# A change to a kernel

A Trainium2 kernel in Tile for eight cores. Each change is traced through the code before it is run; then its result is given, and at the end why.

## The inputs

From the reference program:

~~~python
D_MODEL = 1024
BATCH = 1
SEQ = 2048
DEPTH = 1
N_MIXERS = 2
D_RNN = 1280
LRU_BLOCKS = 16
LRU_BLOCK_W = D_RNN // LRU_BLOCKS
CONV_W = 4
LRU_C = 8.0
N_HEADS = 16
N_KV_HEADS = 4
HEAD_DIM = 64
GROUP = N_HEADS // N_KV_HEADS
WINDOW = 128
ATT_BLOCK = WINDOW
Q_DIM = N_HEADS * HEAD_DIM
KV_DIM = N_KV_HEADS * HEAD_DIM
QKV_DIM = Q_DIM + 2 * KV_DIM
N_GROUPS = 4
EXPERTS_PER_GROUP = 8
N_EXPERTS = N_GROUPS * EXPERTS_PER_GROUP
TOP_K = 2
D_EXPERT = 512
MOE_BLOCK = 128
ALPHA = (2 * DEPTH) ** 0.25
BETA = (8 * DEPTH) ** -0.25
LN_EPS = 1e-5
N_REC_LAYERS = (DEPTH + N_MIXERS - 1) // N_MIXERS
N_ATT_LAYERS = DEPTH // N_MIXERS
kernel_name = 'hybrid_rglru_swa_sink_alibi_hmoe'
~~~

The reference program's inputs, by name, type and shape, before any split over the cores:

~~~text
x: bfloat16 [1, 2048, 1024]
rec_w_in: bfloat16 [1, 1024, 2560]
rec_conv_w: bfloat16 [1, 4, 1280]
rec_conv_b: bfloat16 [1, 1280]
rec_w_r: bfloat16 [1, 16, 80, 80]
rec_b_r: bfloat16 [1, 1280]
rec_w_i: bfloat16 [1, 16, 80, 80]
rec_b_i: bfloat16 [1, 1280]
rec_lambda: bfloat16 [1, 1280]
rec_w_out: bfloat16 [1, 1280, 1024]
att_w_qkv: bfloat16 [0, 1024, 1536]
att_sinks: bfloat16 [0, 16]
att_w_o: bfloat16 [0, 1024, 1024]
moe_w_group: bfloat16 [1, 1024, 4]
moe_b_group: bfloat16 [1, 4]
moe_w_expert: bfloat16 [1, 1024, 32]
moe_b_expert: bfloat16 [1, 32]
moe_w1: bfloat16 [1, 32, 1024, 512]
moe_w3: bfloat16 [1, 32, 1024, 512]
moe_w2: bfloat16 [1, 32, 512, 1024]
ln_g: bfloat16 [1, 2, 1024]
ln_b: bfloat16 [1, 2, 1024]
~~~

## The kernel

This version passes the check below. Parts that the changes do not touch are left out, as marked.

~~~python
import concourse.bass as bass
from concourse import mybir
from concourse.masks import make_identity
from concourse.libnrt import PhysicalAddress, get_dma_mask_from_physical, logical_to_physical_core_id
ACT = mybir.ActivationFunctionType
ALU = mybir.AluOpType
AX = mybir.AxisListType
BF = mybir.dt.bfloat16
F32 = mybir.dt.float32
U32 = mybir.dt.uint32
I32 = mybir.dt.int32
RG = [list(range(8))]
# ... lines 13 to 15 left out
NM = 10
NK = 8
T = 256
CAP = 224
CORES = ("core_a", "core_b", "hbm")
def input_shard_spec():
    return {
        "moe_w1": (None, CORES, None, None),
        "moe_w3": (None, CORES, None, None),
        "moe_w2": (None, CORES, None, None),
    }
def kernel(tc, ins, outs):
    nc = tc.nc
    out = outs[0]
    pid = nc.partition_id()
    v, s, g, te = nc.vector, nc.scalar, nc.gpsimd, nc.tensor
    import contextlib
    with contextlib.ExitStack() as ctx:
        E = ctx.enter_context
        dp = E(tc.tile_pool(name="dram", bufs=1, space=bass.MemoryType.DRAM))
        pp = E(tc.tile_pool(name="psum", bufs=8, space=bass.MemoryType.PSUM))
        cp = E(tc.sbuf_pool(name="const", bufs=1))
        wk = E(tc.sbuf_pool(name="work", bufs=2))
        bp = E(tc.sbuf_pool(name="big", bufs=1))
        def B(name, shape, dt, kb, bufs=1):
            return bp.tile(shape, dt, name=name, offset=int(kb * 1024), bufs=bufs)
        def ps(shape, dt=F32):
# ... lines 43 to 50 stand in the diff
        tri = cp.tile([128, 128], BF, name="tri")
        trm = cp.tile([128, 128], BF, name="trm")
        ones = cp.tile([128, 128], BF, name="ones")
        wr = cp.tile([128, NK, 36], BF, name="wr")
        brow = cp.tile([1, 36], BF, name="brow")
        prm = cp.tile([128, 80], F32, name="prm")
        p1 = tc.sbuf_pool(name="p1", bufs=1)
        P1 = p1.__enter__()
        winx = B("winx", [128, NK, 1280], BF, 0)
        wing = B("wing", [128, NK, 1280], BF, 20)
        w1 = [B(f"w1_{e}", [128, NK, 512], BF, 40 + 8 * e) for e in range(4)]
        wout = B("wout", [128, NM, 1024], BF, 72)
        bd = B("bd", [128, 2, NM, 384], BF, 92)
        wri = B("wri", [80, 2, 16, 80], BF, 117)
# ... lines 65 to 71 stand in the diff
        for i in range(9):
            te.matmul(wps[:], warm[:, 0:128], warm[:], start=True, stop=True)
        xs = ins["x"]
        for t in range(2):
            nc.sync.dma_start(out=x_own[:, t], in_=xs[0, bass.ds(pid * T + t * 128, 128), :])
        hoff = (pid * T + 2045) % 2048
        nc.scalar.dma_start(out=praw[0:40, :], in_=ins["rec_conv_w"][0].rearrange("k (m p) -> (k m) p", p=128))
        nc.scalar.dma_start(out=praw[40:50, :], in_=ins["rec_conv_b"][0].rearrange("(m p) -> m p", p=128))
        nc.scalar.dma_start(out=praw[50:60, :], in_=ins["rec_lambda"][0].rearrange("(m p) -> m p", p=128))
        nc.scalar.dma_start(out=xh[:], in_=xs[0, bass.ds(hoff, 3), :])
        wsrc = ins["rec_w_in"][0].rearrange("(k p) c -> p k c", p=128)
        nc.sync.dma_start(out=winx[:, :, 0:256], in_=wsrc[:, :, 1280:1536])
        nc.sync.dma_start(out=wri[:, 0], in_=ins["rec_w_r"][0].rearrange("n k j -> k n j"))
        nc.sync.dma_start(out=wri[:, 1], in_=ins["rec_w_i"][0].rearrange("n k j -> k n j"))
        nc.sync.dma_start(out=winx[:, :, 256:640], in_=wsrc[:, :, 1536:1920])
        for i, nm in enumerate(["rec_b_r", "rec_b_i"]):
            nc.scalar.dma_start(out=praw[60 + 10 * i:70 + 10 * i, :], in_=ins[nm][0].rearrange("(m p) -> m p", p=128))
        nc.sync.dma_start(out=winx[:, :, 640:896], in_=wsrc[:, :, 1920:2176])
        nc.sync.dma_start(out=winx[:, :, 896:1280], in_=wsrc[:, :, 2176:2560])
        nc.sync.dma_start(out=wing[:, :, 0:640], in_=wsrc[:, :, 0:640])
        nc.sync.dma_start(out=wing[:, :, 640:1280], in_=wsrc[:, :, 640:1280])
        nc.sync.dma_start(out=wout[:], in_=ins["rec_w_out"][0].rearrange("(m p) c -> p m c", p=128))
        nc.sync.dma_start(out=wr[:, :, 0:4], in_=ins["moe_w_group"][0].rearrange("(k p) c -> p k c", p=128))
        nc.sync.dma_start(out=wr[:, :, 4:36], in_=ins["moe_w_expert"][0].rearrange("(k p) c -> p k c", p=128))
        nc.sync.dma_start(out=brow[:, 0:4], in_=ins["moe_b_group"][0:1, :])
        nc.sync.dma_start(out=brow[:, 4:36], in_=ins["moe_b_expert"][0:1, :])
# ... lines 98 to 103 stand in the diff
        t16 = cp.tile([128, 16], F32, name="t16")
        v.memset(t16[:, 0:8], 1.0)
        v.memset(t16[:, 8:16], 0.0)
        m8 = cp.tile([128, 8], F32, name="m8")
        v.tensor_copy(m8[:], t16[:, bass.ds(8 - pid, 8)])
        hm = cp.tile([128, 1], F32, name="hm")
        v.tensor_copy(hm[:], m8[:, 0:1])
        xT = B("xT", [128, NK, T + 3], BF, 122)
        for t in range(2):
            px = ps([128, NK, 128], BF)
            for k in range(NK):
                te.transpose(px[:, k, :], x_own[:, t, k * 128:(k + 1) * 128], idn[:])
            v.tensor_copy(xT[:, :, 3 + t * 128:3 + (t + 1) * 128], px[:])
        pt = ps([128, 60], BF)
        te.transpose(pt[:], praw[0:60, :], idn[0:60, 0:60])
        v.tensor_copy(prm[:, 0:60], pt[:])
        lam = prm[:, 50:60]
        sp1 = P1.tile([128, 10], F32, name="sp1")
        sp2 = P1.tile([128, 10], F32, name="sp2")
        c1h = P1.tile([128, 10], F32, name="c1h")
        c256 = P1.tile([128, 10], F32, name="c256")
# ... lines 125 to 129 left out
        v.tensor_scalar(c1h[:], sp2[:], -4.0, 0.0, ALU.mult, ALU.add)
        v.tensor_scalar(c256[:], sp2[:], -4.0 * T, 0.0, ALU.mult, ALU.add)
        ph = ps([128, NK, 4], BF)
        for k in range(NK):
            te.transpose(ph[:, k, 0:3], xh[:, k * 128:(k + 1) * 128], idn[0:3, 0:3])
        v.tensor_scalar(xT[:, :, 0:3], ph[:, :, 0:3], hm[:], None, ALU.mult)
        cw = lambda k, m: prm[:, k * 10 + m:k * 10 + m + 1]
        cb = lambda m: prm[:, 40 + m:41 + m]
        for lo in range(0, NM, 2):
            g.memset(bd[:, :, lo:lo + 2, :], 0.0)
        xr = B("xr", [128, NM, T + 3], BF, 126.5)
        xc = B("xc", [128, NM, T], BF, 132)
        aa = B("aa", [128, NM, T], F32, 137)
        uu = B("uu", [128, NM, T], F32, 147)
        gx = B("gx", [128, NM, T], BF, 157)
        gt = B("gt", [128, NM, T], BF, 162)
        hh = B("hh", [128, NM, T], BF, 167)
# ... lines 147 to 205 left out
        man = tc.manual_schedule(engines={mybir.EngineType.PE, mybir.EngineType.Activation})
# ... lines 207 to 209 left out
        for m in range(NM + 3):
# ... lines 211 to 213 left out
            if m < NM:
                do_xr(m)
            if m + 2 < NM:
# ... lines 217 to 219 left out
            if 0 <= m - 1 < NM:
                do_conv(m - 1)
            if 0 <= m - 3 < NM:
# ... lines 223 to 225 left out
        at = P1.tile([128, NM], F32, name="at")
# ... lines 227 to 231 left out
        call = B("call", [128, 8, 2 * NM], F32, 117)
        with tc.collective(replica_groups=RG, shared_outs=[call[:]], sems=1) as cc:
            inc = cc.remote_dma_broadcast_einops(call[:], carry[:].rearrange("p a m -> p (a m)"), remote_sem=cc.sems[0], repeat="R p f -> S p R f")
            cc.wait_inc(cc.sems[0], inc, acquire=[call[:]])
        for m in range(NM):
            pq = ps([128, T])
            for k in range(NK):
                te.matmul(pq[:], wing[:, k, m * 128:(m + 1) * 128], xT[:, k, :][:, 3:T + 3], start=(k == 0), stop=(k == NK - 1))
            s.activation(gt[:, m, :], pq[:], ACT.Gelu_apprx_tanh)
        man.__exit__(None, None, None)
        g.memset(ones[:], 1.0)
        g.memset(tri[:], 0.0)
        g.affine_select(out=tri[:], in_=tri[:], compare_op=ALU.is_ge, fill=1.0, base=0, pattern=[[-1, 128]], channel_multiplier=1)
        g.tensor_scalar(trm[:], tri[:], -1.0, None, ALU.add)
        it8 = cp.tile([128, 8], F32, name="it8")
        g.iota(it8[:], pattern=[[1, 8]], base=0, channel_multiplier=0, allow_small_or_imprecise_dtypes=True)
        thr8 = cp.tile([128, 8], F32, name="thr8")
        g.iota(thr8[:], pattern=[[4, 8]], base=0, channel_multiplier=0, allow_small_or_imprecise_dtypes=True)
# ... lines 250 to 266 stand in the diff
        for i, nm in enumerate(["ln_g", "ln_b"]):
            nc.sync.dma_start(out=gb0[:, i, :], in_=ins[nm][0, 0].partition_broadcast(128))
        w3 = [B(f"w3_{e}", [128, NK, 512], BF, 8 * e) for e in range(4)]
        w3src = lambda e: ins["moe_w3"][0, e].rearrange("(k p) f -> p k f", p=128)
        ca = P1.tile([128, NM, 8], F32, name="ca")
        ch = P1.tile([128, NM, 8], F32, name="ch")
        co = P1.tile([128, NM, 8], F32, name="co")
        cv = call[:].rearrange("p r (a m) -> p a m r", a=2)
        m8b = m8[:].unsqueeze(1).to_broadcast([128, NM, 8])
# ... lines 276 to 290 stand in the diff
            rs = wk.tile([128, 1], F32, name="rs")
            for h in range(2):
                v.bn_stats(st[:, h, :], zs[h][:])
            v.bn_aggr(mv[:], st[:])
            v.tensor_scalar(rs[:], mv[:, 1:2], EPS, None, ALU.add)
            s.activation(rs[:], rs[:], ACT.Sqrt)
            for h in range(2):
                hs_ = slice(h * 512, (h + 1) * 512)
                v.scalar_tensor_tensor(tmp[:, hs_], zs[h][:], mv[:, 0:1], gb[:, 0, hs_], ALU.subtract, ALU.mult)
            v.reciprocal(rs[:], rs[:])
            for h in range(2):
                hs_ = slice(h * 512, (h + 1) * 512)
                v.scalar_tensor_tensor(dst[:, hs_], tmp[:, hs_], rs[:], gb[:, 1, hs_], ALU.mult, ALU.add)
        def residual(src):
            zs = [ps([128, 512]) for _ in range(2)]
            for h in range(2):
                for w in range(2):
# ... lines 308 to 337 stand in the diff
            gf = wk.tile([128, 1], F32, name="gf")
            pen = wk.tile([128, 4], F32, name="pen")
            le = wk.tile([128, 4, 8], F32, name="le")
# ... lines 341 to 357 stand in the diff
            d = wk.tile([128, 2], F32, name="d")
            e2 = wk.tile([128, 1], F32, name="e2")
            dn = wk.tile([128, 1], F32, name="dn")
            v.tensor_scalar(d[:, 0:1], gm[:, 0:1], -1.0, None, ALU.mult)
            v.tensor_sub(d[:, 1:2], em[:, 1:2], em[:, 0:1])
            s.activation(ge[:], lg[:, 0:4], ACT.Exp, bias=d[:, 0:1], accum_out=gs[:])
            s.activation(e2[:], d[:, 1:2], ACT.Exp)
# ... lines 365 to 603 stand in the diff
~~~

## The check

Each version is built for the chip and then run in the instruction-level simulator with its race detector on. The run must end, and the outputs must be finite and agree with the reference within bounds. A version can fail by a data race, a semaphore race, a deadlock, NaN or inf, wrong values, a read of memory that it has not written, or a refusal by the build. The simulator fills memory that was never written with NaN and refuses most reads of bytes that still belong to an earlier tile. Tile gives a tile its slot at its first write; tiles of one tag take their slots in the order in which the code first writes them, while other ready work may be reordered; a deadlock over slots is found when the kernel is built.

## Change 1, to the kernel above

~~~diff
--- before.py
+++ after.py
@@ -43,8 +43,8 @@
             return pp.tile(shape, dt, tag="ps", name="ps")
         def after(a, b):
             tc.add_manual_dep(a.ins, b.ins.name, mybir.DependencyInfo(mybir.DependencyClass.Sync, mybir.DependencyReason.DATA), reason="issue order")
-        xg = dp.tile([2048, 1024], BF, name="xg")
-        send = dp.tile([1024, 1024], BF, name="send")
+        xg = [dp.tile([1024, 1024], BF, name=f"xg{t}") for t in range(2)]
+        send = [dp.tile([512, 1024], BF, name=f"send{t}") for t in range(2)]
         x_own = cp.tile([128, 2, 1024], BF, name="x_own")
         x1 = cp.tile([128, 2, 1024], BF, name="x1")
         idn = cp.tile([128, 128], BF, name="idn")
@@ -65,7 +65,7 @@
         dg = B("dg", [128, 4, NM, 128], BF, 107)
         xh = B("xh", [3, 1024], BF, 141)
         praw = P1.tile([96, 128], BF, name="praw")
-        warm = P1.tile([128, 512], BF, name="warm")
+        warm = cp.tile([128, 512], BF, name="warm")
         v.memset(warm[:], 0.0)
         make_identity(nc, idn[:])
         wps = ps([128, 512])
@@ -98,6 +98,13 @@
         w1l = lambda e: nc.sync.dma_start(out=w1[e][:], in_=ins["moe_w1"][0, e].rearrange("(k p) f -> p k f", p=128))
         for e in range(3):
             w1l(e)
+        zv = [send[a // 2][(a % 2) * 256:(a % 2) * 256 + 256, :].rearrange("(p t) d -> p (t d)", t=2) for a in range(4)]
+        def zero_rows(a, dep=None):
+            i = nc.sync.dma_start(out=zv[a].rearrange("p (a b) -> p a b", a=4), in_=warm[:].unsqueeze(1).to_broadcast([128, 4, 512]))
+            if dep is not None:
+                after(i, dep)
+        zero_rows(2)
+        zero_rows(3)
         ew = P1.tile([80, 336], BF, name="ew")
         g.memset(ew[:], 0.0)
         g.affine_select(out=ew[:], in_=ew[:], compare_op=ALU.not_equal, fill=1.0, base=128, pattern=[[-1, 336]], channel_multiplier=1)
@@ -250,17 +257,17 @@
         idA = cp.tile([128, 2, 128], BF, name="idA")
         v.tensor_scalar(idA[:, 0, :], idn[:], AHI, None, ALU.mult)
         v.tensor_scalar(idA[:, 1, :], idn[:], ALPHA - AHI, None, ALU.mult)
-        vc = cp.tile([128, 4, 2, 32], BF, name="vc")
-        g.iota(vc[:, :, 0, :], pattern=[[0, 4], [0, 32]], base=0, channel_multiplier=1, allow_small_or_imprecise_dtypes=True)
-        g.iota(vc[:, :, 1, :].rearrange("p j (c k) -> p j c k", k=2), pattern=[[0, 4], [1, 16], [0, 2]], base=0, channel_multiplier=0, allow_small_or_imprecise_dtypes=True)
-        vo = cp.tile([128, 8, 2, 2], BF, name="vo")
-        g.iota(vo[:], pattern=[[1, 8], [8, 2], [0, 2]], base=-16, channel_multiplier=0, allow_small_or_imprecise_dtypes=True)
+        vc = cp.tile([128, 4, 2, 16], BF, name="vc")
+        g.iota(vc[:, :, 0, :], pattern=[[0, 4], [0, 16]], base=0, channel_multiplier=1, allow_small_or_imprecise_dtypes=True)
+        g.iota(vc[:, :, 1, :].rearrange("p j (c k) -> p j c k", k=2), pattern=[[0, 4], [1, 8], [0, 2]], base=0, channel_multiplier=0, allow_small_or_imprecise_dtypes=True)
+        vo = cp.tile([128, 8, 2], BF, name="vo")
+        g.iota(vo[:], pattern=[[1, 8], [0, 2]], base=-8, channel_multiplier=0, allow_small_or_imprecise_dtypes=True)
         nm8 = cp.tile([128, 8], F32, name="nm8")
         v.tensor_scalar(nm8[:], m8[:], -1.0, 1.0, ALU.mult, ALU.add)
         pj = cp.tile([128, 4], F32, name="pj")
         v.tensor_scalar(pj[:], it8[:, 0:4], 0.0, None, ALU.add)
         v.scalar_tensor_tensor(pj[:], it8[:, bass.ds(pid, 1)].to_broadcast([128, 4]), 4.0, pj[:], ALU.mult, ALU.add)
-        scm = cp.tile([128, 4, 16], F32, name="scm")
+        scm = cp.tile([128, 4, 8], F32, name="scm")
         g.memset(scm[:], 1.0)
         g.memset(scm[:, :, 0:1], 0.0)
         gb0 = B("gb0", [128, 2, 1024], BF, 100)
@@ -276,15 +283,12 @@
         nm8b = nm8[:].unsqueeze(1).to_broadcast([128, NM, 8])
         got = v.tensor_tensor(ca[:], cv[:, 0], m8b, ALU.mult)
         after(w1l(3), got)
-        for e in range(2):
+        for e in range(3):
             after(nc.sync.dma_start(out=w3[e][:], in_=w3src(e)), got)
         v.tensor_tensor(ca[:], ca[:], nm8b, ALU.add)
         v.memset(ca[:, :, 0:1], 0.0)
         v.tensor_tensor(ch[:], cv[:, 1], m8b, ALU.mult)
         v.tensor_tensor_scan(co[:].rearrange("p m r -> p (m r)"), ca[:].rearrange("p m r -> p (m r)"), ch[:].rearrange("p m r -> p (m r)"), 0.0, ALU.mult, ALU.add)
-        for m in range(NM):
-            v.tensor_tensor_scan(hh[:, m, :], aa[:, m, :], uu[:, m, :], co[:, m, 7:8], ALU.mult, ALU.add)
-            (v if m % 3 == 2 or m == 9 else g).tensor_tensor(hh[:, m, :], hh[:, m, :], gt[:, m, :], ALU.mult)
         def layer_norm(zs, tmp, dst, gb):
             st = wk.tile([128, 2, 6], F32, name="st")
             mv = wk.tile([128, 2], F32, name="mv")
@@ -308,30 +312,23 @@
                     te.matmul(zs[h][:], idA[:, w, :], src[:, h * 512:(h + 1) * 512], start=(w == 0), stop=False)
             return zs
         z1 = [B(f"z1_{t}", [128, 1024], F32, 92 + 4 * t) for t in range(2)]
-        x1T = B("x1T", [128, NK, T], BF, 139)
-        xgv = xg[:].rearrange("(r t p) d -> t r p d", r=8, t=2)
-        inf = cp.tile([128, 8, 4], F32, name="inf")
-        info = cp.tile([128, 2, 2], F32, name="info")
+        x1T = [B(f"x1T{t}", [128, NK, 128], BF, 139 + 2 * t) for t in range(2)]
+        it128 = cp.tile([128, 128, 16], BF, name="it128")
+        g.iota(it128[:], pattern=[[1, 128], [0, 16]], base=1, channel_multiplier=0, allow_small_or_imprecise_dtypes=True)
+        inf = [cp.tile([128, 8, 2], F32, name=f"inf{t}") for t in range(2)]
+        info = [cp.tile([128, 2], F32, name=f"info{t}") for t in range(2)]
         gate = cp.tile([128, 2, 2], F32, name="gate")
-        rt = []
-        it128 = B("it128", [128, 128, 32], BF, 160)
-        g.iota(it128[:], pattern=[[1, 128], [0, 32]], base=1, channel_multiplier=0, allow_small_or_imprecise_dtypes=True)
-        zs1 = [residual(x_own[:, t, :]) for t in range(2)]
-        def wout_ln(t):
-            for h in range(2):
-                for m in range(NM):
-                    te.matmul(zs1[t][h][:], hh[:, m, t * 128:(t + 1) * 128], wout[:, m, h * 512:(h + 1) * 512], start=False, stop=(m == NM - 1))
-            layer_norm(zs1[t], z1[t], x1[:, t, :], gb0)
+        P2box = []
         def router(t):
             px = ps([128, NK, 128], BF)
             for k in range(NK):
                 te.transpose(px[:, k, :], x1[:, t, k * 128:(k + 1) * 128], idn[:])
-            s.copy(x1T[:, 0:4, t * 128:(t + 1) * 128], px[:, 0:4, :])
-            v.tensor_copy(x1T[:, 4:8, t * 128:(t + 1) * 128], px[:, 4:8, :])
+            s.copy(x1T[t][:, 0:4, :], px[:, 0:4, :])
+            v.tensor_copy(x1T[t][:, 4:8, :], px[:, 4:8, :])
             pl = ps([128, 36])
             te.matmul(pl[:], ones[0:1, :], brow[:], start=True, stop=False)
             for k in range(NK):
-                te.matmul(pl[:], x1T[:, k, t * 128:(t + 1) * 128], wr[:, k, :], start=False, stop=(k == NK - 1))
+                te.matmul(pl[:], x1T[t][:, k, :], wr[:, k, :], start=False, stop=(k == NK - 1))
             lg = wk.tile([128, 8], F32, name="lg")
             gm = wk.tile([128, 8], F32, name="gm")
             gi = wk.tile([128, 8], U32, name="gi")
@@ -341,17 +338,17 @@
             lef = le[:].rearrange("p a b -> p (a b)")
             em = wk.tile([128, 8], F32, name="em")
             ei = wk.tile([128, 8], U32, name="ei")
-            v.memset(lg[:], -3.0e38)
+            g.memset(lg[:], -3.0e38)
             v.tensor_copy(lg[:, 0:4], pl[:, 0:4])
-            v.max(out=gm[:], in_=lg[:])
+            first = v.max(out=gm[:], in_=lg[:])
             v.max_index(out=gi[:], in_max=gm[:], in_values=lg[:])
             v.tensor_copy(gf[:], gi[:, 0:1])
             v.tensor_scalar(pen[:], it8[:, 0:4], gf[:], -3.0e38, ALU.not_equal, ALU.mult)
             v.tensor_tensor(le[:], pl[:, 4:36].rearrange("p (a b) -> p a b", a=4), pen[:].unsqueeze(2).to_broadcast([128, 4, 8]), ALU.add)
             v.max(out=em[:], in_=lef)
             v.max_index(out=ei[:], in_max=em[:], in_values=lef)
-            v.tensor_copy(info[:, t, :], ei[:, 0:2])
-            return lg, gm, em
+            v.tensor_copy(info[t][:], ei[:, 0:2])
+            return lg, gm, em, first
         def gates(t, lg, gm, em):
             gs = wk.tile([128, 1], F32, name="gs")
             ge = wk.tile([128, 4], F32, name="ge")
@@ -365,239 +362,272 @@
             v.scalar_tensor_tensor(dn[:], e2[:], 1.0, gs[:], ALU.add, ALU.mult)
             v.reciprocal(gate[:, t, 0:1], dn[:])
             v.tensor_mul(gate[:, t, 1:2], gate[:, t, 0:1], e2[:])
-        for t in range(2):
-            wout_ln(t)
-        with tc.collective(replica_groups=RG, shared_outs=[xg[:], inf[:]], sems=2, stream="x") as cc:
-            rts = []
-            tot = cc.remote_dma_broadcast_einops(xgv[0], x1[:, 0, :], remote_sem=cc.sems[0], repeat="R p d -> S R p d", exact_deps=True)
-            for t in range(2):
-                rts.append(router(t))
-            inc = cc.remote_dma_broadcast_einops(inf[:], info[:].rearrange("p t k -> p (t k)"), remote_sem=cc.sems[1], repeat="R p f -> S p R f")
-            tot += cc.remote_dma_broadcast_einops(xgv[1], x1[:, 1, :], remote_sem=cc.sems[0], repeat="R p d -> S R p d", exact_deps=True)
-            cc.wait_inc(cc.sems[1], inc, acquire=[inf[:]])
-            cc.wait_inc(cc.sems[0], tot, acquire=[xg[:]])
-        p1.__exit__(None, None, None)
-        P2 = E(tc.sbuf_pool(name="p2", bufs=1, reuse_waits="tile"))
-        Mk = P2.tile([128, 4, 32], BF, name="Mk")
-        v.tensor_tensor(Mk[:], inf[:].rearrange("p r f -> p (r f)").unsqueeze(1).to_broadcast([128, 4, 32]), pj[:].unsqueeze(2).to_broadcast([128, 4, 32]), ALU.is_equal)
-        Mkv = Mk[:].rearrange("p j (c k) -> p k j c", k=2)
-        M = P2.tile([128, 4, 16], BF, name="M")
-        v.tensor_tensor(M[:], Mkv[:, 0], Mkv[:, 1], ALU.add)
-        Mf = M[:].rearrange("p j c -> p (j c)")
-        cum = P2.tile([128, 64], BF, name="cum")
-        v.tensor_tensor_scan(cum[:], scm[:].rearrange("p j c -> p (j c)"), Mf, 0.0, ALU.mult, ALU.add)
-        pos = ps([128, 4, 16])
-        posf = pos[:].rearrange("p j c -> p (j c)")
-        te.matmul(posf, trm[:], Mf, start=True, stop=False)
-        te.matmul(posf, ones[:], cum[:], start=False, stop=True)
-        MkV = P2.tile([128, 4, 2, 32], BF, name="MkV")
-        for f in range(2):
-            v.tensor_tensor(MkV[:, :, f, :], Mk[:], vc[:, :, f, :], ALU.mult)
-        pk4 = P2.tile([128, 4, 16, 2], F32, name="pk4")
-        for k in range(2):
-            v.scalar_tensor_tensor(pk4[:, :, :, k], pos[:], 1.0, Mkv[:, k], ALU.add, ALU.mult)
-        pk = P2.tile([128, 32], F32, name="pk")
-        v.tensor_reduce(pk[:], pk4[:].rearrange("p j c k -> p (c k) j"), AX.X, ALU.add)
-        lh = P2.tile([128, 2, 32], BF, name="lh")
-        lane = P2.tile([128, 32], BF, name="lane")
-        v.tensor_scalar(lh[:, 1, :], pk[:], 128.0, None, ALU.is_gt)
-        v.scalar_tensor_tensor(lane[:], lh[:, 1, :], -128.0, pk[:], ALU.mult, ALU.add)
-        v.tensor_scalar(lh[:, 0, :], pk[:], 128.0, None, ALU.is_le)
-        rv = P2.tile([128, 2, 4, 2, 32], BF, name="rv")
-        MkVf = MkV[:].rearrange("p j f c -> p (j f) c")
-        for hi in range(2):
-            v.tensor_tensor(rv[:, hi].rearrange("p j f c -> p (j f) c"), MkVf, lh[:, hi, :].unsqueeze(1).to_broadcast([128, 8, 32]), ALU.mult)
-        ohl = B("ohl", [128, 128, 32], BF, 92)
-        for a in range(2):
-            sl = slice(64 * a, 64 * a + 64)
-            v.tensor_tensor(ohl[:, sl, :], it128[:, sl, :], lane[:].unsqueeze(1).to_broadcast([128, 64, 32]), ALU.is_equal)
-        def to_slots(vals):
-            acc = ps([128, 16])
-            vf = vals[:].rearrange("p a j f c -> p (a j f) c")
-            for i in range(32):
-                te.matmul(acc[:], ohl[:, :, i], vf[:, :, i], start=(i == 0), stop=(i == 31))
-            return acc[:].rearrange("p (a j f) -> p a j f", a=2, j=4)
-        pidx = to_slots(rv)
-        gidf = P2.tile([128, 8], F32, name="gidf")
-        gidx = P2.tile([128, 8], U32, name="gidx")
-        gv = lambda a: a.rearrange("p (a j) -> p a j", a=2)
-        v.tensor_copy(gv(gidf[:]), pidx[:, :, :, 0])
-        v.scalar_tensor_tensor(gv(gidx[:]), pidx[:, :, :, 1], 128.0, gv(gidf[:]), ALU.mult, ALU.add)
-        xTg = [B(f"xTg{e}", [128, NK, CAP], BF, 139 + 3.5 * e) for e in range(4)]
-        rows = lambda hi: 96 if hi else 128
-        xqs = {}
-        last_g = None
-        for e in range(4):
-            for hi in range(2):
-                n = rows(hi)
-                xq = B(f"xq{e}{hi}", [128, 1024], BF, 72 + 4 * e + 2 * hi)
-                q = 4 * hi + e
-                last_g = g.indirect_dma_start(out=xq[0:n, :], out_offset=None, in_=xg[:], in_offset=bass.IndirectOffsetOnAxis(ap=gidx[0:n, q:q + 1], axis=0))
-                xqs[e, hi] = xq
-        def turn(e):
-            for hi in range(2):
-                n, lo, xq = rows(hi), 128 * hi, xqs[e, hi]
-                px = ps([128, NK, 128], BF)
-                for k in range(NK):
-                    te.transpose(px[:, k, 0:n], xq[0:n, k * 128:(k + 1) * 128], idn[0:n, 0:n])
-                s.copy(xTg[e][:, 0:4, lo:lo + n], px[:, 0:4, 0:n])
-                v.tensor_copy(xTg[e][:, 4:8, lo:lo + n], px[:, 4:8, 0:n])
+        def to_slots(vals, ohl):
+            acc = ps([128, 8])
+            vf = vals[:].rearrange("p j f c -> p (j f) c")
+            for i in range(16):
+                te.matmul(acc[:], ohl[:, :, i], vf[:, :, i], start=(i == 0), stop=(i == 15))
+            return acc[:].rearrange("p (j f) -> p j f", j=4)
+        def slots(t):
+            P2 = P2box[0]
+            Mk = P2.tile([128, 4, 16], BF, name=f"Mk{t}")
+            v.tensor_tensor(Mk[:], inf[t][:].rearrange("p r k -> p (r k)").unsqueeze(1).to_broadcast([128, 4, 16]), pj[:].unsqueeze(2).to_broadcast([128, 4, 16]), ALU.is_equal)
+            Mkv = Mk[:].rearrange("p j (c k) -> p k j c", k=2)
+            M = P2.tile([128, 4, 8], BF, name=f"M{t}")
+            v.tensor_tensor(M[:], Mkv[:, 0], Mkv[:, 1], ALU.add)
+            Mf = M[:].rearrange("p j c -> p (j c)")
+            cum = P2.tile([128, 32], BF, name=f"cum{t}")
+            v.tensor_tensor_scan(cum[:], scm[:].rearrange("p j c -> p (j c)"), Mf, 0.0, ALU.mult, ALU.add)
+            pos = ps([128, 4, 8])
+            posf = pos[:].rearrange("p j c -> p (j c)")
+            te.matmul(posf, trm[:], Mf, start=True, stop=False)
+            te.matmul(posf, ones[:], cum[:], start=False, stop=True)
+            MkV = P2.tile([128, 4, 2, 16], BF, name=f"MkV{t}")
+            for f in range(2):
+                v.tensor_tensor(MkV[:, :, f, :], Mk[:], vc[:, :, f, :], ALU.mult)
+            pk4 = P2.tile([128, 4, 8, 2], F32, name=f"pk4{t}")
+            for k in range(2):
+                v.scalar_tensor_tensor(pk4[:, :, :, k], pos[:], 1.0, Mkv[:, k], ALU.add, ALU.mult)
+            pk = P2.tile([128, 16], F32, name=f"pk{t}")
+            v.tensor_reduce(pk[:], pk4[:].rearrange("p j c k -> p (c k) j"), AX.X, ALU.add)
+            lane = P2.tile([128, 16], BF, name=f"lane{t}")
+            v.tensor_scalar(lane[:], pk[:], 200.0, None, ALU.min)
+            ohl = B(f"ohl{t}", [128, 128, 16], BF, 92 + 4 * t)
+            for a in range(2):
+                cs = slice(8 * a, 8 * a + 8)
+                v.tensor_tensor(ohl[:, :, cs], it128[:, :, cs], lane[:, cs].unsqueeze(1).to_broadcast([128, 128, 8]), ALU.is_equal)
+            pidx = to_slots(MkV, ohl)
+            gidf = P2.tile([128, 4], F32, name=f"gidf{t}")
+            gidx = P2.tile([128, 4], U32, name=f"gidx{t}")
+            v.tensor_copy(gidf[:], pidx[:, :, 0])
+            v.scalar_tensor_tensor(gidx[:], pidx[:, :, 1], 128.0, gidf[:], ALU.mult, ALU.add)
+            return Mk, M, ohl, gidx
+        def return_rows(t, Mk, M, ohl):
+            P2 = P2box[0]
+            Mkv = Mk[:].rearrange("p j (c k) -> p k j c", k=2)
+            MT2 = P2.tile([128, 2, 8], BF, name=f"MT2{t}")
+            MT = P2.tile([128, 8], BF, name=f"MT{t}")
+            v.tensor_tensor(MT2[:], M[:, 0:2, :], M[:, 2:4, :], ALU.add)
+            v.tensor_tensor(MT[:], MT2[:, 0, :], MT2[:, 1, :], ALU.add)
+            poh = ps([128, 8])
+            te.matmul(poh[:], tri[:], MT[:], start=True, stop=True)
+            V0 = P2.tile([128, 8], F32, name=f"V0{t}")
+            v.tensor_reduce(V0[:], Mkv[:, 0].rearrange("p j c -> p c j"), AX.X, ALU.add)
+            MkW = P2.tile([128, 4, 2, 16], BF, name=f"MkW{t}")
+            v.tensor_tensor(MkW[:, :, 0, :], Mk[:], vo[:].rearrange("p r k -> p (r k)").unsqueeze(1).to_broadcast([128, 4, 16]), ALU.mult)
+            pof = P2.tile([128, 8, 2], F32, name=f"pof{t}")
+            v.tensor_copy(pof[:, :, 0], poh[:])
+            v.tensor_tensor(pof[:, :, 1], poh[:], V0[:], ALU.add)
+            pofv = pof[:].rearrange("p c k -> p (c k)")
+            ovf = P2.tile([128, 16], F32, name=f"ovf{t}")
+            v.tensor_scalar(ovf[:], pofv, 64.0, 4096.0, ALU.is_ge, ALU.mult)
+            pob = P2.tile([128, 16], BF, name=f"pob{t}")
+            v.tensor_tensor(pob[:], pofv, ovf[:], ALU.max)
+            v.tensor_tensor(MkW[:, :, 1, :], Mk[:], pob[:].unsqueeze(1).to_broadcast([128, 4, 16]), ALU.mult)
+            psx = to_slots(MkW, ohl)
+            sif = P2.tile([128, 2, 4], F32, name=f"sif{t}")
+            v.tensor_scalar(sif[:, 0], psx[:, :, 0], 8.0, 64.0, ALU.add, ALU.mult)
+            v.tensor_copy(sif[:, 1], psx[:, :, 1])
+            sidx = P2.tile([128, 4], U32, name=f"sidx{t}")
+            v.tensor_tensor(sidx[:], sif[:, 0], sif[:, 1], ALU.add)
+            return sidx
+        xq = [[B(f"xq{t}{e}", [128, 1024], BF, 72 + 8 * t + 2 * e) for e in range(4)] for t in range(2)]
+        xTg = [[B(f"xTg{t}{e}", [128, NK, 128], BF, 139 + 8 * t + 2 * e) for e in range(4)] for t in range(2)]
+        hT = [[B(f"hT{t}{e}", [128, 4, 128], BF, 155 + 4 * t + e) for e in range(4)] for t in range(2)]
         w2 = [B(f"w2_{e}", [128, 4, 1024], BF, 107 + 8 * e) for e in range(4)]
-        zt = B("zt", [128, 2048], BF, 100)
-        g.memset(zt[:], 0.0)
-        w2l = lambda e: after(nc.sync.dma_start(out=w2[e][:], in_=ins["moe_w2"][0, e].rearrange("(k p) f -> p k f", p=128)), last_g)
-        w3l = lambda e: after(nc.sync.dma_start(out=w3[e][:], in_=w3src(e)), last_g)
-        w2l(0)
-        sv = send[:].rearrange("(a p t) d -> a p (t d)", p=128, t=2)
-        for a in range(4):
-            after(nc.sync.dma_start(out=sv[a], in_=zt[:]), last_g)
-        w2l(1); w3l(2); w3l(3); w2l(2); w2l(3)
-        hT = B("hT", [128, 4, 4, CAP], BF, 153)
-        def up(e):
-            for mt in range(4):
-                p13 = ps([128, 2, CAP])
+        w2src = lambda e: ins["moe_w2"][0, e].rearrange("(k p) f -> p k f", p=128)
+        def gather(t, gidx):
+            for e in range(4):
+                i = g.indirect_dma_start(out=xq[t][e][:], out_offset=None, in_=xg[t][:], in_offset=bass.IndirectOffsetOnAxis(ap=gidx[:, e:e + 1], axis=0))
+            return i
+        def turn(t, e):
+            px = ps([128, NK, 128], BF)
+            for k in range(NK):
+                te.transpose(px[:, k, :], xq[t][e][:, k * 128:(k + 1) * 128], idn[:])
+            s.copy(xTg[t][e][:, 0:4, :], px[:, 0:4, :])
+            v.tensor_copy(xTg[t][e][:, 4:8, :], px[:, 4:8, :])
+        def up(t, e, a=0, z=4):
+            for mt in range(a, z):
+                p13 = ps([128, 2, 128])
                 for w, ww in enumerate((w1, w3)):
                     for k in range(NK):
-                        te.matmul(p13[:, w, :], ww[e][:, k, mt * 128:(mt + 1) * 128], xTg[e][:, k, :], start=(k == 0), stop=(k == NK - 1))
-                sg = P2.tile([128, CAP], F32, name="sg", bufs=2)
+                        te.matmul(p13[:, w, :], ww[e][:, k, mt * 128:(mt + 1) * 128], xTg[t][e][:, k, :], start=(k == 0), stop=(k == NK - 1))
+                sg = P2box[0].tile([128, 128], F32, name="sg", bufs=2)
                 s.activation(sg[:], p13[:, 0, :], ACT.Silu)
-                v.tensor_tensor(hT[:, e, mt, :], sg[:], p13[:, 1, :], ALU.mult)
-        sc = []
-        def down(e):
-            for hi in range(2):
-                n, lo, q = rows(hi), 128 * hi, 4 * hi + e
-                yq = P2.tile([128, 1024], BF, name="yq", bufs=3)
+                v.tensor_tensor(hT[t][e][:, mt, :], sg[:], p13[:, 1, :], ALU.mult)
+        sc = [[], []]
+        def down(t, e, sidx):
+            yq = P2box[0].tile([128, 1024], BF, name="yq", bufs=3)
+            for h in range(2):
+                py = ps([128, 512])
+                for kt in range(4):
+                    te.matmul(py[:], hT[t][e][:, kt, :], w2[e][:, kt, h * 512:(h + 1) * 512], start=(kt == 0), stop=(kt == 3))
+                (v.tensor_copy if h else s.copy)(yq[:, h * 512:(h + 1) * 512], py[:])
+            i = g.indirect_dma_start(out=send[t][:], out_offset=bass.IndirectOffsetOnAxis(ap=sidx[:, e:e + 1], axis=0), in_=yq[:], in_offset=None, bounds_check=511, oob_is_err=False)
+            for o in sc[t]:
+                tc.declare_no_dep(i.ins, o.ins, reason="the slots of a core have distinct return rows")
+            sc[t].append(i)
+        W = [B(f"W{t}", [128, 4, 128], BF, 163 + 2 * t) for t in range(2)]
+        itr = B("itr", [128, 4, 8, 16], F32, 167)
+        rcv = [B(f"rcv{t}", [128, 4, 1024], BF, 72 + 8 * t) for t in range(2)]
+        fin = [B(f"fin{t}", [128, 1024], BF, 88 + 2 * t) for t in range(2)]
+        def owner_rows(t):
+            P2 = P2box[0]
+            ge9 = P2.tile([128, 2, 9], F32, name=f"ge9{t}")
+            D8 = P2.tile([128, 2, 8], F32, name=f"D8{t}")
+            ec = P2.tile([128, 2], F32, name=f"ec{t}")
+            v.memset(ge9[:], 0.0)
+            v.tensor_tensor(ge9[:, :, 0:8], info[t][:].unsqueeze(2).to_broadcast([128, 2, 8]), thr8[:].unsqueeze(1).to_broadcast([128, 2, 8]), ALU.is_ge)
+            v.tensor_tensor(D8[:], ge9[:, :, 0:8], ge9[:, :, 1:9], ALU.subtract)
+            v.tensor_reduce(ec[:], ge9[:, :, 1:8], AX.X, ALU.add)
+            Db = P2.tile([128, 8], BF, name=f"Db{t}")
+            v.tensor_tensor(Db[:], D8[:, 0], D8[:, 1], ALU.add)
+            po8 = ps([128, 8])
+            te.matmul(po8[:], tri[:], Db[:], start=True, stop=True)
+            pw = P2.tile([128, 2, 8], F32, name=f"pw{t}")
+            v.tensor_tensor(pw[:], D8[:], po8[:].unsqueeze(1).to_broadcast([128, 2, 8]), ALU.mult)
+            opos = P2.tile([128, 2], F32, name=f"opos{t}")
+            v.tensor_reduce(opos[:], pw[:], AX.X, ALU.add)
+            same = P2.tile([128, 1], F32, name=f"same{t}")
+            v.tensor_tensor(same[:], ec[:, 0:1], ec[:, 1:2], ALU.is_equal)
+            v.tensor_tensor(opos[:, 1:2], opos[:, 1:2], same[:], ALU.add)
+            oo2 = P2.tile([128, 2], F32, name=f"oo2{t}")
+            v.tensor_scalar(oo2[:], opos[:], 64.0, 8192.0, ALU.is_ge, ALU.mult)
+            v.tensor_tensor(opos[:], opos[:], oo2[:], ALU.add)
+            v.scalar_tensor_tensor(opos[:], ec[:], 64.0, opos[:], ALU.mult, ALU.add)
+            itf = itr[:].rearrange("p q r c -> p (q r c)")
+            wa = B(f"wa{t}", [128, 512], BF, 104 + t)
+            wb = B(f"wb{t}", [128, 512], BF, 106)
+            v.tensor_scalar(wa[:], itf, opos[:, 0:1], gate[:, t, 0:1], ALU.is_equal, ALU.mult)
+            v.tensor_scalar(wb[:], itf, opos[:, 1:2], gate[:, t, 1:2], ALU.is_equal, ALU.mult)
+            v.tensor_tensor(wa[:], wa[:], wb[:], ALU.add)
+            return wa
+        def owner_turn(t, wa):
+            px = ps([128, 4, 128], BF)
+            for c in range(4):
+                te.transpose(px[:, c, :], wa[:, c * 128:(c + 1) * 128], idn[:])
+            v.tensor_copy(W[t][:], px[:])
+        def give_back(t):
+            with tc.collective(replica_groups=RG, shared_outs=[rcv[t][:]], sems=1, stream=f"y{t}") as cc:
+                inc = cc.remote_dma_broadcast_einops(rcv[t][:].rearrange("p q d -> p (q d)"), send[t][:].rearrange("(s q) d -> s (q d)", q=4), remote_sem=cc.sems[0], rearrange="R (S p) f -> S (R p) f")
+                cc.wait_inc(cc.sems[0], inc, acquire=[rcv[t][:]])
+        def combine(t):
+            zs = residual(x1[:, t, :])
+            for h in range(2):
+                for c in range(4):
+                    te.matmul(zs[h][:], W[t][:, c, :], rcv[t][:, c, h * 512:(h + 1) * 512], start=False, stop=(c == 3))
+            z2 = B(f"z2{t}", [128, 1024], F32, 92 + 4 * t)
+            layer_norm(zs, z2, fin[t], gb1)
+        allo = [B(f"allo{t}", [128, 8, 1024], BF, 40 + 16 * t) for t in range(2)]
+        ov = out[0].rearrange("(r t p) d -> t p r d", r=8, t=2)
+        def collect(t, parts):
+            cw = 1024 // parts
+            with tc.collective(replica_groups=RG, shared_outs=[allo[t][:]], sems=parts, stream=f"o{t}") as cc:
+                for arm in tc.SwitchCoreId([mybir.EngineType.Pool, mybir.EngineType.SP], n=128):
+                    rank = arm.logical % 8
+                    node = arm.node_id_4
+                    phys = [logical_to_physical_core_id(arm.logical - rank + r, node) for r in range(8)]
+                    masks = [get_dma_mask_from_physical(phys[r], phys[0]) for r in range(8)]
+                    if rank:
+                        pa = PhysicalAddress.from_phys(phys[0], node_id=node)
+                        for i in range(parts):
+                            cs = slice(i * cw, (i + 1) * cw)
+                            cc.remote_dma(allo[t][:, rank, cs], fin[t][:, cs], remote_sem=cc.sems[i], pid=pa.pnc, routing_id=pa.rid, dma_engine_mask=masks[rank])
+                    else:
+                        cc.wait_entry_barrier(synchronizes=[allo[t][:]])
+                        nc.sync.dma_start(out=ov[t, :, 0], in_=fin[t][:])
+                        for i in range(parts):
+                            cs = slice(i * cw, (i + 1) * cw)
+                            cc.wait_inc(cc.sems[i], sum(bin(m).count("1") for m in masks[1:]), acquire=[allo[t][:, :, cs]])
+                            nc.sync.dma_start(out=ov[t, :, 1:8, cs], in_=allo[t][:, 1:8, cs])
+        def warm_up(n):
+            wp = ps([128, 512])
+            for i in range(n):
+                te.matmul(wp[:], warm[:, 0:128], warm[:], start=True, stop=True)
+        man = tc.manual_schedule(engines={mybir.EngineType.PE, mybir.EngineType.DVE})
+        man.__enter__()
+        zs1 = [residual(x_own[:, t, :]) for t in range(2)]
+        for t in range(2):
+            for m in range(NM):
+                if t == 0:
+                    v.tensor_tensor_scan(hh[:, m, :], aa[:, m, :], uu[:, m, :], co[:, m, 7:8], ALU.mult, ALU.add)
+                    (v if m % 3 == 2 or m == 9 else g).tensor_tensor(hh[:, m, :], hh[:, m, :], gt[:, m, :], ALU.mult)
                 for h in range(2):
-                    py = ps([128, 512])
-                    for kt in range(4):
-                        te.matmul(py[0:n, :], hT[:, e, kt, lo:lo + n], w2[e][:, kt, h * 512:(h + 1) * 512], start=(kt == 0), stop=(kt == 3))
-                    (v.tensor_copy if h else s.copy)(yq[0:n, h * 512:(h + 1) * 512], py[0:n, :])
-                i = g.indirect_dma_start(out=send[:], out_offset=bass.IndirectOffsetOnAxis(ap=sidx[0:n, q:q + 1], axis=0), in_=yq[0:n, :], in_offset=None, bounds_check=1023, oob_is_err=False)
-                for o in sc:
-                    tc.declare_no_dep(i.ins, o.ins, reason="the slots of a core have distinct return rows")
-                sc.append(i)
-        man = tc.manual_schedule(engines={mybir.EngineType.PE})
-        man.__enter__()
-        turn(0)
-        up(0)
-        MT = P2.tile([128, 16], BF, name="MT")
-        MT2 = P2.tile([128, 2, 16], BF, name="MT2")
-        v.tensor_tensor(MT2[:], M[:, 0:2, :], M[:, 2:4, :], ALU.add)
-        v.tensor_tensor(MT[:], MT2[:, 0, :], MT2[:, 1, :], ALU.add)
-        poh = ps([128, 16])
-        te.matmul(poh[:], tri[:], MT[:], start=True, stop=True)
-        V0 = P2.tile([128, 16], F32, name="V0")
-        v.tensor_reduce(V0[:], Mkv[:, 0].rearrange("p j c -> p c j"), AX.X, ALU.add)
-        pof = P2.tile([128, 16, 2], F32, name="pof")
-        v.tensor_copy(pof[:, :, 0], poh[:])
-        v.tensor_tensor(pof[:, :, 1], poh[:], V0[:], ALU.add)
-        pofv = pof[:].rearrange("p c k -> p (c k)")
-        ovf = P2.tile([128, 32], F32, name="ovf")
-        v.tensor_scalar(ovf[:], pofv, 64.0, 4096.0, ALU.is_ge, ALU.mult)
-        pob = P2.tile([128, 32], BF, name="pob")
-        v.tensor_tensor(pob[:], pofv, ovf[:], ALU.max)
-        MkW = P2.tile([128, 4, 2, 32], BF, name="MkW")
-        v.tensor_tensor(MkW[:, :, 0, :], Mk[:], vo[:].rearrange("p r t k -> p (r t k)").unsqueeze(1).to_broadcast([128, 4, 32]), ALU.mult)
-        v.tensor_tensor(MkW[:, :, 1, :], Mk[:], pob[:].unsqueeze(1).to_broadcast([128, 4, 32]), ALU.mult)
-        rw = P2.tile([128, 2, 4, 2, 32], BF, name="rw")
-        for hi in range(2):
-            v.tensor_tensor(rw[:, hi].rearrange("p j f c -> p (j f) c"), MkW[:].rearrange("p j f c -> p (j f) c"), lh[:, hi, :].unsqueeze(1).to_broadcast([128, 8, 32]), ALU.mult)
-        psx = to_slots(rw)
-        sif = P2.tile([128, 2, 8], F32, name="sif")
-        v.tensor_scalar(gv(sif[:, 0]), psx[:, :, :, 0], 16.0, 64.0, ALU.add, ALU.mult)
-        v.tensor_copy(gv(sif[:, 1]), psx[:, :, :, 1])
-        sidx = P2.tile([128, 8], U32, name="sidx")
-        v.tensor_tensor(sidx[:], sif[:, 0], sif[:, 1], ALU.add)
-        turn(1)
-        up(1)
-        down(0)
-        down(1)
-        turn(2)
-        up(2)
-        for t in range(2):
-            gates(t, *rts[t])
-        gb1 = B("gb1", [128, 2, 1024], BF, 168)
+                    te.matmul(zs1[t][h][:], hh[:, m, t * 128:(t + 1) * 128], wout[:, m, h * 512:(h + 1) * 512], start=False, stop=(m == NM - 1))
+        layer_norm(zs1[0], z1[0], x1[:, 0, :], gb0)
+        rts = [None, None]
+        sl = [None, None]
+        sx = [None, None]
+        with tc.collective(replica_groups=RG, shared_outs=[xg[0][:], xg[1][:], inf[0][:], inf[1][:]], sems=4, stream="x") as cc:
+            def send_x(t):
+                inc = cc.remote_dma_broadcast_einops(xg[t][:].rearrange("(r p) d -> r p d", r=8), x1[:, t, :], remote_sem=cc.sems[2 * t], repeat="R p d -> S R p d")
+                cc.wait_inc(cc.sems[2 * t], inc, acquire=[xg[t][:]])
+            def send_info(t):
+                inc = cc.remote_dma_broadcast_einops(inf[t][:].rearrange("p r k -> p (r k)"), info[t][:], remote_sem=cc.sems[2 * t + 1], repeat="R p k -> S p (R k)")
+                cc.wait_inc(cc.sems[2 * t + 1], inc, acquire=[inf[t][:]])
+            send_x(0)
+            rts[0] = router(0)
+            after(nc.sync.dma_start(out=w3[3][:], in_=w3src(3)), rts[0][3])
+            after(nc.sync.dma_start(out=w2[0][:], in_=w2src(0)), rts[0][3])
+            send_info(0)
+            p1.__exit__(None, None, None)
+            P2box.append(E(tc.sbuf_pool(name="p2", bufs=1, reuse_waits="tile")))
+            sl[0] = slots(0)
+            g0i = gather(0, sl[0][3])
+            sx[0] = return_rows(0, *sl[0][:3])
+            warm_up(6)
+            man.__exit__(None, None, None)
+            man = tc.manual_schedule(engines={mybir.EngineType.PE})
+            man.__enter__()
+            turn(0, 0)
+            up(0, 0, 0, 2)
+            layer_norm(zs1[1], z1[1], x1[:, 1, :], gb0)
+            turn(0, 1)
+            up(0, 0, 2, 4)
+            rts[1] = router(1)
+            send_info(1)
+            send_x(1)
+            up(0, 1, 0, 2)
+            turn(0, 2)
+            up(0, 1, 2, 4)
+            for a in range(2):
+                zero_rows(a, g0i)
+            for e in range(1, 4):
+                after(nc.sync.dma_start(out=w2[e][:], in_=w2src(e)), g0i)
+            sl[1] = slots(1)
+            gather(1, sl[1][3])
+            up(0, 2, 0, 2)
+            turn(0, 3)
+            up(0, 2, 2, 4)
+            sx[1] = return_rows(1, *sl[1][:3])
+            up(0, 3)
+        gb1 = B("gb1", [128, 2, 1024], BF, 169)
         for i, nm in enumerate(["ln_g", "ln_b"]):
             nc.sync.dma_start(out=gb1[:, i, :], in_=ins[nm][0, 1].partition_broadcast(128))
-        itr = B("itr", [128, 4, 8, 16], F32, 164)
         g.iota(itr[:], pattern=[[1, 4], [64, 8], [4, 16]], base=0, channel_multiplier=0, allow_small_or_imprecise_dtypes=True)
-        infl = info[:].rearrange("p t k -> p (t k)")
-        ge9 = P2.tile([128, 4, 9], F32, name="ge9")
-        D8 = P2.tile([128, 4, 8], F32, name="D8")
-        ec = P2.tile([128, 4], F32, name="ec")
-        v.memset(ge9[:], 0.0)
-        v.tensor_tensor(ge9[:, :, 0:8], infl.unsqueeze(2).to_broadcast([128, 4, 8]), thr8[:].unsqueeze(1).to_broadcast([128, 4, 8]), ALU.is_ge)
-        v.tensor_tensor(D8[:], ge9[:, :, 0:8], ge9[:, :, 1:9], ALU.subtract)
-        v.tensor_reduce(ec[:], ge9[:, :, 1:8], AX.X, ALU.add)
-        Db = P2.tile([128, 2, 8], BF, name="Db")
-        D8v = D8[:].rearrange("p (t k) c -> p k t c", k=2)
-        v.tensor_tensor(Db[:], D8v[:, 0], D8v[:, 1], ALU.add)
-        po8 = ps([128, 16])
-        te.matmul(po8[:], tri[:], Db[:].rearrange("p t c -> p (t c)"), start=True, stop=True)
-        pw = P2.tile([128, 2, 2, 8], F32, name="pw")
-        po8v = po8[:].rearrange("p (t c) -> p t c", t=2)
-        v.tensor_tensor(pw[:], D8[:].rearrange("p (t k) c -> p t k c", k=2), po8v.unsqueeze(2).to_broadcast([128, 2, 2, 8]), ALU.mult)
-        opos = P2.tile([128, 2, 2], F32, name="opos")
-        v.tensor_reduce(opos[:], pw[:], AX.X, ALU.add)
-        ecv = ec[:].rearrange("p (t k) -> p t k", k=2)
-        same = P2.tile([128, 2], F32, name="same")
-        v.tensor_tensor(same[:], ecv[:, :, 0], ecv[:, :, 1], ALU.is_equal)
-        v.tensor_tensor(opos[:, :, 1], opos[:, :, 1], same[:], ALU.add)
-        oof = opos[:].rearrange("p t k -> p (t k)")
-        oo2 = P2.tile([128, 4], F32, name="oo2")
-        v.tensor_scalar(oo2[:], oof, 64.0, 8192.0, ALU.is_ge, ALU.mult)
-        v.tensor_tensor(oof, oof, oo2[:], ALU.add)
-        v.scalar_tensor_tensor(oof, ec[:], 64.0, oof, ALU.mult, ALU.add)
-        W = B("W", [128, 2, 4, 128], BF, 160)
-        itf = itr[:].rearrange("p q r c -> p (q r c)")
-        wab = []
-        for t in range(2):
-            wa = B(f"wa{t}", [128, 512], BF, 104 + t)
-            wb = B(f"wb{t}", [128, 512], BF, 166 + t)
-            v.tensor_scalar(wa[:], itf, opos[:, t, 0:1], gate[:, t, 0:1], ALU.is_equal, ALU.mult)
-            v.tensor_scalar(wb[:], itf, opos[:, t, 1:2], gate[:, t, 1:2], ALU.is_equal, ALU.mult)
-            v.tensor_tensor(wa[:], wa[:], wb[:], ALU.add)
-            wab.append(wa)
-        turn(3)
-        up(3)
-        down(2)
-        for t in range(2):
-            px = ps([128, 4, 128], BF)
-            for c in range(4):
-                te.transpose(px[:, c, :], wab[t][:, c * 128:(c + 1) * 128], idn[:])
-            v.tensor_copy(W[:, t], px[:])
-        down(3)
-        zs2 = [residual(x1[:, t, :]) for t in range(2)]
-        rcv = [B(f"rcv{t}", [128, 4, 1024], BF, 72 + 8 * t) for t in range(2)]
-        with tc.collective(replica_groups=RG, shared_outs=[r[:] for r in rcv], sems=2, stream="y") as cc:
-            incs = []
-            for t in range(2):
-                incs.append(cc.remote_dma_broadcast_einops(rcv[t][:].rearrange("p q d -> p (q d)"), send[t * 512:(t + 1) * 512, :].rearrange("(s q) d -> s (q d)", q=4), remote_sem=cc.sems[t], rearrange="R (S p) f -> S (R p) f"))
-            for t in range(2):
-                cc.wait_inc(cc.sems[t], incs[t], acquire=[rcv[t][:]])
-        fin = B("fin", [128, 2, 1024], BF, 88)
-        for t in range(2):
-            for h in range(2):
-                for c in range(4):
-                    te.matmul(zs2[t][h][:], W[:, t, c, :], rcv[t][:, c, h * 512:(h + 1) * 512], start=False, stop=(c == 3))
-            z2 = B("z2", [128, 1024], F32, 92, bufs=2)
-            layer_norm(zs2[t], z2, fin[:, t, :], gb1)
+        for e in range(4):
+            down(0, e, sx[0])
+        give_back(0)
+        gates(0, *rts[0][:3])
+        wa0 = owner_rows(0)
+        turn(1, 0)
+        turn(1, 1)
+        up(1, 0)
+        owner_turn(0, wa0)
+        up(1, 1)
+        turn(1, 2)
+        turn(1, 3)
+        combine(0)
+        up(1, 2)
+        gates(1, *rts[1][:3])
+        wa1 = owner_rows(1)
+        up(1, 3)
+        collect(0, 1)
+        owner_turn(1, wa1)
+        for e in range(4):
+            down(1, e, sx[1])
+        give_back(1)
+        warm_up(18)
+        combine(1)
         man.__exit__(None, None, None)
-        allo = B("allo", [128, 8, 2, 1024], BF, 40)
-        ov = out[0].rearrange("(r t p) d -> t p r d", r=8, t=2)
-        with tc.collective(replica_groups=RG, shared_outs=[allo[:]], sems=2, stream="o") as cc:
-            for arm in tc.SwitchCoreId([mybir.EngineType.Pool, mybir.EngineType.SP], n=128):
-                rank = arm.logical % 8
-                node = arm.node_id_4
-                phys = [logical_to_physical_core_id(arm.logical - rank + r, node) for r in range(8)]
-                masks = [get_dma_mask_from_physical(phys[r], phys[0]) for r in range(8)]
-                if rank:
-                    pa = PhysicalAddress.from_phys(phys[0], node_id=node)
-                    for t in range(2):
-                        cc.remote_dma(allo[:, rank, t, :], fin[:, t, :], remote_sem=cc.sems[t], pid=pa.pnc, routing_id=pa.rid, dma_engine_mask=masks[rank])
-                else:
-                    cc.wait_entry_barrier(synchronizes=[allo[:]])
-                    for t in range(2):
-                        nc.sync.dma_start(out=ov[t, :, 0], in_=fin[:, t, :])
-                        cc.wait_inc(cc.sems[t], sum(bin(m).count("1") for m in masks[1:]), acquire=[allo[:, :, t, :]])
-                        nc.sync.dma_start(out=ov[t, :, 1:8], in_=allo[:, 1:8, t, :])
+        collect(1, 2)
~~~

### Trace

1. Hunks in the diff's order.
 - `xg`, `send`: each DRAM tile split in two per token half.
 - `warm`: from `P1` to `cp`.
 - `zero_rows`: zeroes `send` from `warm`, in place of `zt`.
 - `vc`, `vo`, `scm`: 16 columns become 8, 32 become 16.
 - `w3` prefetch: three experts; scans moved later.
 - `x1T`: one tile at 139 becomes two at 139 and 141; `it128` goes to `cp`; `inf` and `info` split.
 - `router`: memset on Pool, returns `first`.
 - Routing, experts and return: per-half functions with new tiles `xq`, `xTg`, `hT`, `W`, `rcv`, `fin`, `allo` at fixed offsets.
 - Schedule: PE and DVE manual first, then PE alone; collectives `x`, `y0`, `y1`, `o0`, `o1`.

2. Does `zero_rows` cover its rows? `zv[a]` takes 256 rows of `send[a // 2]`, seen as [128, 2048]. Its split with a=4 gives [128, 4, 512], the shape of the broadcast `warm`. Rows 2 and 3 belong to `send[1]` and are zeroed early; rows 0 and 1 belong to `send[0]` and are zeroed after `g0i`. `warm` has been written by `v.memset(warm[:], 0.0)`. All four calls stand in the code before `down(0, ...)` or `down(1, ...)`, so the scatter into the same DRAM tile has an access dependency on them. This closes.

3. Does the move of `warm` matter? `warm_up` reads it after `p1.__exit__`. In `cp` it outlives `p1`, so the reads at `warm_up(6)` and `warm_up(18)` meet memory that was written. The `const` growth is 1 KiB plus 4 KiB for `it128`. The highest printed `big` end moves from 172 to 173 KiB (`gb1`, 4 KiB from 169). The left-out lines prevent an exact total, and the routing tiles shrink.

4. Are the indices in range? `vc` gives the lane in row 0 and the source core 0..7 in row 1. `gidx` is core*128 + lane, at most 1023, inside `xg[t]` with 1024 rows. `sidx` is (vo + 8)*64 + position with `vo` from -8, thus core*64 + 0..63, at most 511; overflows get 4096 and are dropped by `bounds_check=511`. An unused slot sums to zero in `psx`: (0 + 8)*64 = 512, also dropped. An unused gather slot reads row 0, which is harmless.

5. Are the PSUM slots enough on an ordered PE? `zs1` holds four of eight. `layer_norm(zs1[0])` frees two before `router(0)`. `router`, `slots` and `return_rows` take two each, and `warm_up` and `turn` one each, all with short lives. `zs1[1]` stays until `layer_norm(zs1[1], ...)`, after two `p13` tiles. At least four slots keep turning over, so no PSUM wait is needed from a later PE instruction.

6. The `big` offsets follow, in KiB, with sizes. `z1[0]` is 92–96 and `ohl0` (128*16*2 = 4096 bytes) is 92–96, written after the first norm. `z1[1]` is 96–100 and `ohl1` the same, written after the second norm. `w2[0]` is 107–115, over the spent `dg`. `aa` is 137–147 and its scans stand before `router(0)`. These run in the order their bytes are handed on.

7. `x1T[t]` starts at `139 + 2 * t` and holds 8*128*2 = 2048 bytes: `x1T[0]` is 139–141, `x1T[1]` is 141–143. `xTg[t][e]` starts at `139 + 8 * t + 2 * e` with the same size: `xTg[0][0]` is 139–141, `xTg[0][1]` is 141–143, `xTg[0][3]` is 145–147, `xTg[1][0]` is 147–149. So `x1T[1]` and `xTg[0][1]` are the same bytes exactly. Who takes them first?

8. For half 0 the order is `router(0)`, then `turn(0, 0)`: `x1T[0]` is written, read by the `pl` matmuls, and only then is `xTg[0][0]` written. This hand-over closes.

9. For 141–143 the code order is `turn(0, 1)`, `up(0, 0, 2, 4)`, `rts[1] = router(1)`, `send_info(1)`, `send_x(1)`, `up(0, 1, 0, 2)`, `turn(0, 2)`, `up(0, 1, 2, 4)`. `turn(0, 1)` writes `xTg[0][1]` by `s.copy(xTg[t][e][:, 0:4, :], px[:, 0:4, :])`, its first write, which takes the bytes. `router(1)` then writes `x1T[1]` by `s.copy(x1T[t][:, 0:4, :], px[:, 0:4, :])`, also its first write. The creation of `x1T` in an earlier line reserves nothing, since the place comes at the first write.

10. Can `x1T[1]` get the bytes? They must be released by `xTg[0][1]`, whose last reader is `te.matmul(p13[:, w, :], ..., xTg[t][e][:, k, :], ...)` in `up(0, 1, 2, 4)`. Those matmuls are on the PE, whose order is fixed by `tc.manual_schedule(engines={mybir.EngineType.PE})`. Ahead of them on that queue stand the router's `te.matmul(pl[:], x1T[t][:, k, :], wr[:, k, :], ...)` for t=1, which need the writes of `x1T[1]`. So the copy waits for `up(0, 1)`, `up(0, 1)` stands behind the router matmuls, and these wait for the copy. The Trainium skill's TensorE page states that matmuls start and complete in program order, and only weight loads are pulled ahead, so the queue cannot break this either.

11. Could the scheduler reorder out of it? The PE is manual at this point, the second `man.__enter__()` precedes `turn(0, 0)`, and its exit is after `combine(1)`. Free order on Scalar, Vector or Pool does not move PE work. The other order, `x1T[1]` before `xTg[0][1]`, would need the router's `px` transposes ahead of `turn(0, 1)`, which the PE order excludes. The cycle is closed.

12. The rest, briefly. `hT` is 155–163, `W` 163–167, `itr` 167–169 and `gb1` 169–173, over tiles of the finished recurrence. `wb0` and `wb1` share 106, in sequence. `collect(0, 1)` puts `allo0` on 40–56, over `w1[0]` and `w1[1]`, after their last `up`. `rcv` replaces the spent `xq`. None of these is met before `router(1)`.

13. Weighing: steps 9 to 11 give a cycle that does not depend on timing: bytes 141–143 are held by `xTg[0][1]` until matmuls queued behind the matmuls that need `x1T[1]` there. Since the place wait is formed while building, the build should report it as a deadlock before any simulated value exists.

Verdict before the run: it deadlocks (chance of passing: 4 in 100).

### Result

The version deadlocked.

~~~text
concourse.bass_interp.DeadlockException: Deadlock detected!
Tile allo0_885 (needed by I-2201, InstRemoteDMABroadcastHostgenTriggerAnt from kernel.py::525) is waiting for a slot of tag 'offset=40960 bytes=16384 bufs=1 align_bytes=32' of pool 'big' (bufs=1); live tiles on the bytes of that tag's free slots: w1_0_133, w1_1_134.
Tile allo1_886 (needed by I-2504, InstRemoteDMABroadcastHostgenTriggerAnt from kernel.py::525) is waiting for a slot of tag 'offset=57344 bytes=16384 bufs=1 align_bytes=32' of pool 'big' (bufs=1); live tiles on the bytes of that tag's free slots: w1_2_135, w1_3_136.
Tile rcv0_881 (needed by I-1720, InstRemoteDMABroadcastHostgenTriggerAnt from kernel.py::511) is waiting for a slot of tag 'offset=73728 bytes=8192 bufs=1 align_bytes=32' of pool 'big' (bufs=1); live tiles on the bytes of that tag's free slots: xq02_852, xq03_853.
Tile x1T1_842 (needed by I-1255, InstTensorCopy from kernel.py::326) is waiting for a slot of tag 'offset=144384 bytes=2048 bufs=1 align_bytes=32' of pool 'big' (bufs=1); all of that tag's slots are held by xTg01_859.
If the tiles on a line above must be live at the same time, raise bufs= for their tag or give some of them another tag.
If tiles on the same bytes must be live at the same time, give one of them other bytes, for example with offset= or a larger ring window.
Core 0, ins I-1256, InstTensorCopy from kernel.py::327 deadlocked waiting for instruction I-1255, InstTensorCopy from kernel.py::326 to complete in instruction I-1256
Core 0, ins I-1259, InstMatmult from kernel.py::331 deadlocked waiting for instruction I-1255, InstTensorCopy from kernel.py::326 to complete in instruction I-1259
Core 0, ins I-1260, InstMatmult from kernel.py::331 deadlocked waiting for instruction I-1255, InstTensorCopy from kernel.py::326 to complete in instruction I-1260
Core 0, ins I-1260, InstMatmult from kernel.py::331 deadlocked waiting for instruction I-1259, InstMatmult from kernel.py::331 to start in instruction I-1260
[cut]
~~~

## Trying a fix

Steps 9 and 10 found this fault. The fourth Tile line shows it: x1T1_842, offset 144384 (141 KiB), held by xTg01_859, first write I-1255. I-1259 and I-1260 are the router matmuls. The allo0, allo1 and rcv0 lines follow from the stopped PE queue.

~~~diff
--- before.py
+++ after.py
@@ -313,5 +313,5 @@
             return zs
         z1 = [B(f"z1_{t}", [128, 1024], F32, 92 + 4 * t) for t in range(2)]
-        x1T = [B(f"x1T{t}", [128, NK, 128], BF, 139 + 2 * t) for t in range(2)]
+        x1T = [B(f"x1T{t}", [128, NK, 128], BF, 139 + 8 * t) for t in range(2)]
         it128 = cp.tile([128, 128, 16], BF, name="it128")
         g.iota(it128[:], pattern=[[1, 128], [0, 16]], base=1, channel_multiplier=0, allow_small_or_imprecise_dtypes=True)
~~~

`x1T[1]` moves to 147–149 KiB, over the spent `uu` and the later `xTg[1][0]`. `router(1)` writes and reads it before `turn(1, 0)` first writes that tile, so the hand-over follows the PE order, as at 139 for half 0. No space is added. The other printed offsets hand over in code order. The risk left is a fault in the new collectives or left-out lines that the deadlock hid. Chance of passing: 77 in 100.

The patched version passed the check.

The run confirms that a new place for `x1T[1]` ends the deadlock and that the forecast's doubt about hidden faults did not come true in the simulator; the patched version was not run on a chip. The patch cures the fault and gives up nothing of the interleaving. That `uu` has no later reader in the left-out lines was assumed. Another place to mend is the order, with `router(1)` before `turn(0, 1)`, at the cost of part of the interleaving; no run tested it.

## Why change 1 failed

The deciding rule is in the check's text: Tile gives a tile its slot at its first write, and a deadlock over slots is found when the kernel is built. A slot wait therefore closes a cycle when no other slot of the tag can come free and the holder's last reader stands, on a fixed engine order, behind a reader of the waiting tile.

The kernel before the change also laid `xTg` over `x1T` from 139. There both `router(t)` calls stood before the first `turn`, so the router's tile had been written and read before any expert tile asked for its bytes.

On a chip. The build stops while the instructions are being ordered, so no program exists and nothing reaches a chip.

The trace in hindsight. The verdict was right, and by the true cause: steps 7, 9 and 10 hold. Step 12 errs twice, without effect. "`W` 163–167": each `W[t]` holds 4 * 128 * 2 = 1024 bytes, so the tiles are 163–164 and 165–166. "None of these is met before `router(1)`": `up(0, 0, 0, 2)` and `up(0, 0, 2, 4)` write `hT[0][0]` at 155 before it. Step 11 gives a wrong reason for excluding the other order: the router's `px` transposes need only `x1` and a PSUM slot, so the PE can run `turn(0, 1)` and then them while the copy into `xTg[0][1]` still waits. What excludes `x1T[1]` taking the bytes first is that Tile keeps the first writes of tiles on the same bytes in program order, and `turn(0, 1)` stands before `router(1)` in the code. Step 3 leaves the space total to left-out lines. The patched version keeps the lines of steps 3 to 5, apart from the place of `x1T[1]`, and its pass settles their doubts on space, indices and PSUM slots for the check. The trace names no second fault, and the run showed none.

To carry over. When a change interleaves two halves of work over tiles at fixed offsets, compare the offsets of every tile pair of the two halves. Check that the earlier writer's last reader does not stand, on a manually ordered engine, behind the later writer's readers.
